# Forward pass of a hybrid convolution, retention and attention model

A Trainium2 kernel in Tile, and a series of changes to it. Each change is traced through the code, then its result is given.

The kernel keeps the residual stream feature-major in eight SBUF tiles `self.x[k]` of 128 features by 512 tokens and runs a gated convolution mixer, an FFN, a retention layer, an attention layer and two MLPs over it. Weights arrive in the order of `plan()` as units on the sync queue, are split into a high and a low `F32R` part, and are multiplied on TensorE as three products into PSUM tiles from `psm` and `psa`. Vector, scalar and GpSimd work that should run beside the matmuls is held as pieces in first-in, first-out lanes, from which `tick` takes pieces at each lane's rate and `flush` takes all that remain. RMS statistics are formed by `compact`, which sums squares over partitions with matmuls, then `rsqrt`, `diag` and `spread`. Tile supplies the semaphores from the order in which the code issues reads and writes, and gives out pool slots as earlier tiles are released.

## The inputs

The reference program's inputs, by name, type and shape:

~~~text
x: float32 [1, 512, 1024]
norm_mix_g: float32 [1, 1024]
w_in: float32 [1, 1024, 2560]
conv_a_w: float32 [1, 3, 512]
conv_b_w: float32 [1, 31, 512]
conv_b_b: float32 [1, 512]
ln_b_g: float32 [1, 512]
ln_b_b: float32 [1, 512]
w_out: float32 [1, 1024, 1024]
norm_ffn_g: float32 [1, 1024]
w_gate: float32 [1, 1024, 2816]
w_up: float32 [1, 1024, 2816]
conv_ffn_w: float32 [1, 3, 2816]
w_down: float32 [1, 2816, 1024]
norm_final_g: float32 [1024]
mix_norm_g_2: float32 [2, 1024]
ret_w_in_2: float32 [1, 1024, 6144]
ret_gn_g_2: float32 [1, 2048]
ret_w_out_2: float32 [1, 2048, 1024]
att_w_in_2: float32 [1, 1024, 3072]
att_rel_bias_2: float32 [1, 16, 320]
att_w_out_2: float32 [1, 1024, 1024]
mlp_norm_g_2: float32 [2, 1024]
mlp_w1_2: float32 [2, 1024, 4096]
mlp_w2_2: float32 [2, 4096, 1024]
final_norm_g_2: float32 [1024]
~~~

## The kernel

This version passes the check below. Parts that the changes do not touch are left out, as marked.

~~~python
from collections import deque
from contextlib import ExitStack
import concourse.bass as bass
import concourse.tile as tile
from concourse import mybir
F32 = mybir.dt.float32
F32R = mybir.dt.float32r
AF = mybir.ActivationFunctionType
ALU = mybir.AluOpType
PSUM = bass.MemoryType.PSUM
P = 128
S = 512
D = 1024
KD = D // P
NB = S // P
FF_GROUPS = ((0, 8), (8, 8), (16, 6))
MLP_GROUPS = ((0, 8), (8, 8), (16, 8), (24, 8))
NEG = -1.0e30
ST = (13, 19)
WU = 10
W1, SPL, PL, SQ = 4, (0, 1, 4, 6), (), 2
YD = 8
LN = (16, 0, 8, 3)
LS, LP = 3, 0
N0, N1, R1, R2 = 14, 0, 1.76, 1.5
def fm(name, k0, nk, m):
    return (name, tuple((k0 + k, m * P, P) for k in range(nk)))
def fm2(name, k0, nk, m):
    return (name, tuple((k0 + k, mm * P, P) for mm in (m, m + 1) for k in range(nk)))
def tm(name, k0, nk, c0, w):
    return (name, tuple((k0 + k, c0, w) for k in range(nk)))
MIX_ORDER = [m for i in range(4) for m in (16 + i, 12 + i)]
MIX_ORDER += [m for i in range(4) for m in (8 + i, i)]
MIX_ORDER += [4 + i for i in range(4)]
def grouped(up, down):
    out = list(up[0])
    for g in range(len(down)):
        nxt = up[g + 1] if g + 1 < len(up) else []
        out += nxt[:2] + list(down[g]) + nxt[2:]
    return out
def ffn_units():
    up = [[fm(n, 0, 8, f) for f in range(f0, f0 + nf) for n in ("w_gate", "w_up")] for f0, nf in FF_GROUPS]
    down = [[fm("w_down", f0, nf, m) for m in range(8)] for f0, nf in FF_GROUPS]
    return grouped(up, down)
def mlp_units(l):
    up = [[fm(f"w1_{l}", 0, 8, f) for f in range(f0, f0 + nf)] for f0, nf in MLP_GROUPS]
    down = [[fm(f"w2_{l}", f0, nf, m) for m in range(8)] for f0, nf in MLP_GROUPS]
    return grouped(up, down)
def ret_units():
    out = []
    wo = lambda h: [fm2("ret_out", 4 * h, 4, m) for m in range(0, 8, 2)]
    for h in range(4):
        out += [tm("ret_in", 2 * k, 2, 2048 + 512 * h, 512) for k in range(4)]
        out += [fm("ret_in", 0, 8, m) for m in (2 * h, 2 * h + 1, 8 + 2 * h, 9 + 2 * h)]
        if 0 < h < 3:
            out += wo(h - 1)
        out += [fm("ret_in", 0, 8, 32 + 4 * h + e) for e in range(4)]
    return out + wo(2) + wo(3)
def att_units():
    out = []
    for c in range(2):
        out += [tm("att_in", 2 * k, 2, 2048 + 512 * c, 512) for k in range(4)]
    for p in range(8):
        out += [fm("att_in", 0, 8, p), fm("att_in", 0, 8, 8 + p)]
    for k in range(0, 8, 4):
        out += [fm2("att_out", k, 4, m) for m in range(0, 8, 2)]
    return out
def plan():
    u = [fm("w_in", 0, 8, m) for m in MIX_ORDER]
    u += [fm2("w_out", k, 4, m) for k in (0, 4) for m in range(0, 8, 2)]
    u += ffn_units()
    u += ret_units() + mlp_units(0)
    u += att_units() + mlp_units(1)
    return u
def unit_cols(u):
    return sum(w for _, _, w in u[1])
def vec_layout():
    cols, at = {}, 0
    for name, n in (("norm_mix", 8), ("conv_a", 12), ("conv_b", 124), ("conv_bb", 4), ("ln_g", 4), ("ln_b", 4),
                    ("norm_ffn", 8), ("conv_f", 66), ("norm_fin", 8), ("mix2_0", 8), ("mix2_1", 8), ("gn", 16),
                    ("mlpn_0", 8), ("mlpn_1", 8), ("fin2", 8)):
        cols[name] = at
        at += n
    return cols, at
VEC, NVEC = vec_layout()
class Kern:
    def __init__(self, ctx, tc, wts, xT, vec, cst, dec, bias, out, stop=None):
# ... lines 88 to 90 left out
        pool = lambda name, bufs, **k: ctx.enter_context(tc.tile_pool(name=name, bufs=bufs, **k))
        self.cpool = pool("const", 1)
        self.xpool = pool("x", 1)
        self.hpool = pool("h", 1)
        self.rawp = pool("raw", 4)
        self.spl = pool("spl", 4)
        self.tmp = pool("tmp", 2)
        self.psm = pool("psm", 4, space=PSUM)
        self.psa = pool("psa", 4, space=PSUM)
        self.units = plan()
        self.off = [0]
# ... lines 102 to 112 left out
    def load_unit(self):
        u = self.n_dma
        cols = unit_cols(self.units[u])
        t = self.rawp.tile([P, 1024], F32, tag="raw", name="raw")
        src = self.wts[self.off[u]:self.off[u + 1]].rearrange("(p c) -> p c", c=cols)
        self.nc.sync.dma_start(out=t[:, :cols], in_=src)
        self.raw[u] = t
        self.n_dma += 1
    def split_half(self):
# ... lines 122 to 125 left out
        if h == 0:
            hi = self.spl.tile([P, 1024], F32R, tag="whi", name="whi")
            lo = self.spl.tile([P, 1024], F32R, tag="wlo", name="wlo")
# ... lines 129 to 136 left out
    def split_to(self, n):
        while self.n_split < min(n, 2 * len(self.units)):
            self.split_half()
    def unit(self, spec):
        u = self.n_used
        assert self.units[u] == spec, (u, self.units[u], spec)
        self.n_used += 1
        self.split_to(2 * (u + self.ahead))
        return self.split_t[u]
    def acc3(self, ps, wh, wl, xh, xl, first, last):
        mm = self.nc.tensor.matmul
        mm(ps, wh, xh, start=first, stop=False)
        mm(ps, wl, xh, start=False, stop=False)
        mm(ps, wh, xl, start=False, stop=last)
    def job(self, spec, ops, mids=None):
        hi, lo = self.unit(spec)
        ps = self.psm.tile([P, S], F32, tag="mm", name="mm")
        nk = len(spec[1])
        for k in range(nk):
            if mids and k in mids:
                mids[k]()
            w = slice(k * P, (k + 1) * P)
            self.acc3(ps, hi[:, w], lo[:, w], ops[k][0], ops[k][1], k == 0, k == nk - 1)
            self.tick()
        return ps
    def pair(self, specs, ops, mids=None):
        step = 0
        ws = [self.unit(s) for s in specs]
        pss = [self.psm.tile([P, S], F32, tag="mm", name="mm") for _ in specs]
# ... lines 166 to 176 left out
    def half_pair(self, spec, ops, evac):
        hi, lo = self.unit(spec)
        nk = len(spec[1]) // 2
        for j in range(2):
            ps = self.psm.tile([P, S], F32, tag="mm", name="mm")
            for k in range(nk):
                w = slice((j * nk + k) * P, (j * nk + k + 1) * P)
                self.acc3(ps, hi[:, w], lo[:, w], ops[k][0], ops[k][1], k == 0, k == nk - 1)
                self.tick()
            evac(spec[1][j * nk][1] // P, ps)
    def quad(self, specs, ops, evac):
        ws = [self.unit(s) for s in specs]
        pss = [self.psa.tile([P, S], F32, tag="aux", name="aux")]
        pss += [self.psm.tile([P, S], F32, tag="mm", name="mm") for _ in range(3)]
        for k in range(4):
            for j in range(4):
                hi, lo = ws[j // 2]
                w = slice(((j % 2) * 4 + k) * P, ((j % 2) * 4 + k + 1) * P)
                self.acc3(pss[j], hi[:, w], lo[:, w], ops[k][0], ops[k][1], k == 0, k == 3)
                self.tick()
        for j in range(4):
            evac(specs[j // 2][1][(j % 2) * 4][1] // P, pss[j])
    def token_major(self, spec, ops):
        mm = self.nc.tensor.matmul
        pss = [self.psa.tile([P, S], F32, tag="aux", name="aux")]
        pss += [self.psm.tile([P, S], F32, tag="mm", name="mm") for _ in range(NB - 1)]
        for k2 in range(4):
            hi, lo = self.unit(spec(k2))
            for i in range(NB):
                for j in range(2):
# ... lines 207 to 209 left out
                    mm(pss[i], ops[k][0][:, t], hi[:, w], start=k == 0, stop=False)
                    mm(pss[i], ops[k][0][:, t], lo[:, w], start=False, stop=False)
                    mm(pss[i], ops[k][1][:, t], hi[:, w], start=False, stop=k == KD - 1)
                    self.tick()
        return pss
    def beside(self, pieces, rate=None, lane=0):
        while len(self.lanes) <= lane:
            self.lanes.append([deque(), 1.0, 0.0])
        self.lanes[lane][0].extend(pieces)
        if rate is not None:
            self.lanes[lane][1] = rate
    def tick(self):
        self.ticks += 1
        if self.ticks % 4 == 1 and self.n_split < 2 * (self.n_used + self.ahead):
            self.split_to(self.n_split + 1)
        for lane in self.lanes:
            lane[2] = lane[2] + lane[1] if lane[0] else 0.0
            while lane[0] and lane[2] >= 1.0:
                lane[0].popleft()()
                lane[2] -= 1.0
    def flush(self):
        while any(lane[0] for lane in self.lanes):
            for lane in self.lanes:
                if lane[0]:
                    lane[0].popleft()()
    def v(self, name, i):
        c = VEC[name] + i
        return self.vec[:, c:c + 1]
    def t512(self, tag, dt=F32, pool=None, cols=S):
        return (pool or self.tmp).tile([P, cols], dt, tag=tag, name=tag)
    def hilo(self, tag, src, pool, cols=S):
        hi = pool.tile([P, cols], F32R, tag=tag + "h", name=tag + "h")
        lo = pool.tile([P, cols], F32R, tag=tag + "l", name=tag + "l")
        self.nc.scalar.copy(hi, src)
        self.nc.vector.tensor_tensor(lo, src, hi.bitcast(F32), ALU.subtract)
        return hi, lo
    def begin_norm(self, gain, gain2=None):
        self.ng, self.ng2 = gain, gain2
        self.preload(AF.Sqrt)
        self.ops = [None] * KD
        self.sq = {}
    def norm_tile(self, k):
        self.norm_operand(k)
        self.norm_square(k)
    def norm_operand(self, k):
        nc = self.nc
        hi = self.hpool.tile([P, S], F32R, tag=f"hh{k}", name=f"hh{k}")
        lo = self.hpool.tile([P, S], F32R, tag=f"hl{k}", name=f"hl{k}")
        x = self.x[k]
        nc.scalar.activation(hi, x, AF.Copy, scale=self.ng(k))
        nc.vector.scalar_tensor_tensor(lo, x, self.ng(k), hi.bitcast(F32), op0=ALU.mult, op1=ALU.subtract)
        self.ops[k] = (hi, lo)
    def norm_square(self, k):
        x = self.x[k]
        for j, g in enumerate((None, self.ng2) if self.ng2 else (None,)):
            self.square(j, k, x, 1.0 if g is None else g(k))
    def square(self, j, k, x, scale):
        if k == 0:
            sq = self.t512("rs", pool=self.hpool) if j else self.t512("acc", pool=self.cpool)
            self.sq[j] = [sq]
        else:
            sq = self.t512("sq")
        self.nc.scalar.activation(sq, x, AF.Square, scale=scale)
        if k == KD - 1 and self.last_apart:
            self.sq[j].append(sq)
        elif k:
            self.sum_eng.tensor_tensor(self.sq[j][0], self.sq[j][0], sq, ALU.add)
    def compact(self, tiles, value):
        ps = self.psa.tile([P, S], F32, tag="aux", name="aux")
        for b in range(NB):
            for i, t in enumerate(tiles):
                self.nc.tensor.matmul(ps[:, b:b + 1], t[:, b * P:(b + 1) * P], value,
                                      start=i == 0, stop=i == len(tiles) - 1)
        return ps[:, :NB]
    def rsqrt(self, var, eps, tag):
        nc = self.nc
        n = var.shape[-1]
        small = lambda t: self.tmp.tile([P, NB], F32, tag=t, name=t)[:, :n]
        v, s, r0, t = small("rq_v"), small("rq_s"), small("rq_r"), small("rq_t")
        r = self.tmp.tile([P, NB], F32, tag=tag, name=tag)[:, :n]
        if eps is None:
            v = var
        else:
            nc.vector.tensor_scalar(v, var, eps, None, op0=ALU.add)
        nc.scalar.activation(s, v, AF.Sqrt)
        nc.vector.reciprocal(r0, s)
        nc.vector.tensor_tensor(t, r0, r0, ALU.mult)
        nc.vector.tensor_tensor(t, t, v, ALU.mult)
        nc.vector.tensor_scalar(t, t, -0.5, 1.5, op0=ALU.mult, op1=ALU.add)
        nc.vector.tensor_tensor(r, r0, t, ALU.mult)
        return r
    def diag(self, r):
        dg = self.t512("sq")
        for b in range(NB):
            self.nc.vector.tensor_scalar(dg[:, b * P:(b + 1) * P], self.ident, r[:, b:b + 1], None, op0=ALU.mult)
        return dg
    def spread(self, dg):
        ps = self.psa.tile([P, S], F32, tag="aux", name="aux")
        self.nc.tensor.matmul(ps, self.ones, dg, start=True, stop=True)
        return ps
    def preload(self, func):
        t = self.tmp.tile([P, 1], F32, tag="pre", name="pre")
        self.nc.scalar.activation(t, self.one, func)
    def stat1(self, then=None):
        self.r1 = self.rsqrt(self.compact(self.sq[0], self.avg), 1e-6, "r1")
        if then is not None:
            self.preload(then)
        self.rc = self.r1
        self.dg = self.diag(self.rc)
    def stat2(self):
        self.rs = self.t512("rs", pool=self.hpool)
        self.nc.scalar.copy(self.rs, self.spread(self.dg))
    def warm_up(self):
        z = self.t512("sq")
        self.nc.vector.memset(z, 0.0)
        z = z.bitcast(mybir.dt.bfloat16)
        ps = self.psa.tile([P, S], F32, tag="aux", name="aux")
        for i in range(WU):
            self.nc.tensor.matmul(ps, z[:, :P], z[:, :S], start=True, stop=True)
    def start(self):
        nc = self.nc
        self.x = [self.xpool.tile([P, S], F32, tag=f"x{k}", name=f"x{k}") for k in range(KD)]
        self.vec = self.cpool.tile([P, NVEC], F32, tag="vec", name="vec")
        self.csb = self.cpool.tile([P, 2 * P + 1], F32, tag="csb", name="csb")
        self.one = self.cpool.tile([P, 1], F32, tag="one", name="one")
        nc.vector.memset(self.one, 1.0)
        nc.scalar.dma_start(out=self.vec, in_=self.vecd)
        self.warm_up()
        self.ident = self.csb[:, 0:P]
        self.ones = self.csb[:, P:2 * P]
        self.avg = self.csb[:, 2 * P:2 * P + 1]
        for k in range(KD):
            nc.sync.dma_start(out=self.x[k], in_=self.xT[k * P:(k + 1) * P, :])
            if k in (0, W1):
                self.load_unit()
            if k == 1:
                nc.scalar.dma_start(out=self.csb, in_=self.cst[:, 0:2 * P + 1])
        self.begin_norm(lambda k: self.v("norm_mix", k))
        for k in range(KD):
            self.norm_operand(k)
            if k in SPL:
                self.lo_pool = SPL.index(k) in PL
                self.split_half()
                self.lo_pool = False
            if k >= SQ:
                self.first_square(k - SQ)
        for k in range(KD - SQ, KD):
            self.first_square(k)
    def first_square(self, k):
        nc = self.nc
        if k == 0:
            self.sq[0] = [self.t512("acc", pool=self.cpool)]
        acc = self.sq[0][0]
        sq = self.t512("sq") if k else acc
        nc.gpsimd.tensor_tensor(sq, self.x[k], self.x[k], ALU.mult)
        if k:
            nc.vector.tensor_tensor(acc, acc, sq, ALU.add)
    def add_x(self, m, ps, final):
        self.nc.vector.tensor_tensor(self.x[m], ps, self.x[m], ALU.add)
        if final:
            self.norm_tile(m)
    def conv(self, out, src, name, stride, i, taps, n, acc, bias=None):
        eng = self.nc.vector
        def tap(t):
            w = self.v(name, t * stride + i)
            s = src[:, t:t + S]
            if t == 0:
                if bias is None:
                    self.nc.scalar.activation(acc, s, AF.Copy, scale=w)
                else:
                    eng.tensor_scalar(acc, s, w, bias, op0=ALU.mult, op1=ALU.add)
            else:
                eng.scalar_tensor_tensor(out if t == taps - 1 else acc, s, w, acc, op0=ALU.mult, op1=ALU.add)
        return [(lambda t=t: tap(t)) for t in range(taps)]
    def mixer(self):
        nc, tc = self.nc, self.tc
        with ExitStack() as ctx:
            mp = ctx.enter_context(tc.tile_pool(name="mix1", bufs=1))
            tp = ctx.enter_context(tc.tile_pool(name="mix2", bufs=2))
            up = [self.t512(f"up{i}", pool=mp, cols=S + 30) for i in range(4)]
            ap = [self.t512(f"ap{i}", pool=mp, cols=S + 2) for i in range(4)]
            uc = [self.t512(f"uc{i}", pool=mp) for i in range(4)]
            for t in up:
                nc.gpsimd.memset(t[:, 0:15], 0.0)
                nc.gpsimd.memset(t[:, S + 15:S + 30], 0.0)
            for t in ap:
                nc.gpsimd.memset(t[:, 0:1], 0.0)
                nc.gpsimd.memset(t[:, S + 1:S + 2], 0.0)
            ca = [None] * 4
            taps = {}
            yop = [None] * 8
            st = {}
            def ln_sum():
                while self.lanes[1][0]:
                    self.lanes[1][0].popleft()()
                a = st["sum"] = self.t512("cp", pool=tp)
                b = self.t512("cp", pool=tp)
                nc.vector.tensor_tensor(a, uc[0], uc[1], ALU.add)
                nc.vector.tensor_tensor(b, uc[2], uc[3], ALU.add)
                nc.vector.tensor_tensor(a, a, b, ALU.add)
            def ln_sub():
                self.preload(AF.Sqrt)
                ps = self.spread(st["sum"])
                for i in range(4):
                    nc.vector.scalar_tensor_tensor(uc[i], ps, -1.0 / 512, uc[i], op0=ALU.mult, op1=ALU.add)
                    nc.scalar.activation(up[i][:, 0:S], uc[i], AF.Square, scale=2.0 ** 0.5)
                    if i % 2:
                        nc.vector.tensor_tensor(up[i][:, 0:S], up[i][:, 0:S], up[i - 1][:, 0:S], ALU.add)
            def ln_var():
                r = self.rsqrt(self.compact([t[:, 0:S] for t in up[1::2]], self.avg), 1e-5, "lr")
                st["d"] = self.diag(r)
                self.preload(AF.Silu)
                if LS: self.split_to(2 * (self.n_used + LS))
            def ln_out():
                while self.lanes[2][0]:
                    self.lanes[2][0].popleft()()
                ps = self.spread(st["d"])
                ys = []
                def first(i):
                    t = self.t512("gt", pool=tp)
                    nc.vector.tensor_tensor(t, uc[i], ps, ALU.mult)
                    y = self.t512("sg", pool=tp)
                    nc.scalar.activation(y, t, AF.Silu, scale=self.v("ln_g", i), bias=self.v("ln_b", i))
                    ys.append(y)
                first(0)
                for i in range(4):
                    if i < 3:
                        first(i + 1)
                    yop[4 + i] = self.hilo(f"yb{i}", ys[i], mp)
            def ev_gate(i, ps):
                t = self.t512("gt", pool=tp)
                nc.vector.tensor_tensor(t, ps, self.rs, ALU.mult)
                sg = self.t512("sg", pool=tp)
                nc.scalar.activation(sg, t, AF.Sigmoid)
                s2 = self.t512("s2", pool=tp)
                nc.vector.tensor_tensor(s2, sg, self.rs, ALU.mult)
                return s2
            def ev_val(i, ps, s2):
                nc.vector.tensor_tensor(up[i][:, 15:15 + S], ps, s2, ALU.mult)
                if i == 0:
                    def tap(t):
                        w = self.v("conv_b", t * 4 + i)
                        pr = uc[i] if t == 0 else self.t512("cp", pool=tp)
                        bias = self.v("conv_bb", i) if t == 0 else 0.0
                        nc.scalar.activation(pr, up[i][:, t:t + S], AF.Identity, scale=w, bias=bias)
                        if t:
                            nc.gpsimd.tensor_tensor(uc[i], uc[i], pr, ALU.add)
                    self.beside([(lambda t=t: tap(t)) for t in range(31)], 0.35, 1)
                    return
                cst = {}
                def first(half):
                    cst[half] = self.psa.tile([P, S], F32, tag="aux", name="aux")
                    if half == 0:
                        nc.vector.tensor_scalar(cst[0], up[i][:, 0:S], self.v("conv_b", i), self.v("conv_bb", i),
                                                op0=ALU.mult, op1=ALU.add)
                    else:
                        nc.vector.tensor_scalar(cst[1], up[i][:, 1:1 + S], self.v("conv_b", 4 + i), None, op0=ALU.mult)
                def dtap(t):
                    acc = cst[t % 2] if i == 1 else cst[0]
                    out = uc[i] if t >= 29 and (t == 30 or i == 1) else acc
                    nc.vector.scalar_tensor_tensor(out, up[i][:, t:t + S], self.v("conv_b", t * 4 + i), acc,
                                                   op0=ALU.mult, op1=ALU.add)
                def dlast():
                    nc.vector.scalar_tensor_tensor(cst[0], up[i][:, 30:30 + S], self.v("conv_b", 120 + i), cst[0],
                                                   op0=ALU.mult, op1=ALU.add)
                    nc.vector.tensor_tensor(uc[i], cst[0], uc[i], ALU.add)
                if i == 1:
                    self.beside([lambda: first(0), lambda: first(1)] + [(lambda t=t: dtap(t)) for t in range(2, 30)] + [dlast],
                                0.86, 0)
                    return
                taps[i] = [lambda: first(0)] + [(lambda t=t: dtap(t)) for t in range(1, 31)]
                if i == 3:
                    self.beside([f for p in zip(taps[2], taps[3]) for f in p], 0.86, 0)
                    nop = [lambda: None]
                    self.beside([ln_sum] + nop * LN[0] + [ln_sub] + nop * LN[2] + [ln_var]
                                + nop * LN[3] + [ln_out], 0.86, 0)
            def ev_cg(i, ps):
                t2 = self.t512("s2", pool=tp)
                nc.vector.tensor_tensor(t2, ps, rs2, ALU.mult)
                return t2
            def ev_ah(i, ps, t2):
                nc.vector.tensor_tensor(ap[i][:, 1:1 + S], ps, t2, ALU.mult)
                acc = self.t512("ca", pool=tp)
                ca[i] = ap[i][:, 0:S]
                for f in self.conv(acc, ap[i], "conv_a", 4, i, 3, S, acc):
                    f()
                nc.vector.tensor_tensor(ca[i], acc, self.rs, ALU.mult)
            def ev_bg(i, ps):
                y = self.t512("gt", pool=tp)
                nc.vector.tensor_tensor(y, ps, ca[i], ALU.mult)
                def parts():
                    yop[i] = self.hilo(f"ya{i}", y, mp)
                self.beside([lambda: None] * YD + [parts], 1.0, 2)
            spec = lambda j: fm("w_in", 0, 8, MIX_ORDER[j])
            mid = {ST[0]: lambda: self.stat1(AF.Sigmoid), ST[1]: self.stat2}
            pa, pb = self.pair((spec(0), spec(1)), self.ops, mid)
            self.lo_pool = True
# ... lines 507 to 530 left out
            for m in range(0, 8, 2):
                self.half_pair(fm2("w_out", 0, 4, m), yop[:4], lambda mm, ps: self.add_x(mm, ps, False))
            self.flush()
            self.begin_norm(lambda k: self.v("norm_ffn", k))
            self.quad([fm2("w_out", 4, 4, m) for m in (0, 2)], yop[4:], lambda mm, ps: self.add_x(mm, ps, True))
            for m in (4, 6):
                self.half_pair(fm2("w_out", 4, 4, m), yop[4:], lambda mm, ps: self.add_x(mm, ps, True))
    def ffn(self):
        self.lo_pool = False
        nc, tc = self.nc, self.tc
        with ExitStack() as ctx:
            yp = ctx.enter_context(tc.tile_pool(name="ffy", bufs=10))
            tp = ctx.enter_context(tc.tile_pool(name="fft", bufs=2))
# ... lines 544 to 547 left out
            def ev(f, pg, pu):
                gp = gpads[f % 2]
                nc.vector.tensor_tensor(gp[:, 1:1 + S], pg, self.rs, ALU.mult)
                acc = self.t512("cf", pool=tp)
                for c in self.conv(acc, gp, "conv_f", 22, f, 3, S, acc):
                    c()
                sg = self.t512("sf", pool=tp)
                nc.scalar.activation(sg, acc, AF.Silu)
                vv = self.t512("vf", pool=tp)
                nc.vector.tensor_tensor(vv, pu, self.rs, ALU.mult)
# ... lines 558 to 561 left out
            g2 = self.cpool.tile([P, 8], F32, tag="g2", name="g2")
# ... lines 563 to 565 left out
            def upjobs(fs):
                for f in fs:
                    a = self.job(fm("w_gate", 0, 8, f), ops)
                    b = self.job(fm("w_up", 0, 8, f), ops)
                    ys[f] = ev(f, a, b)
# ... lines 571 to 589 left out
    def retention(self):
        nc, tc = self.nc, self.tc
        with ExitStack() as ctx:
            rp = ctx.enter_context(tc.tile_pool(name="ret1", bufs=1))
            tp = ctx.enter_context(tc.tile_pool(name="ret2", bufs=4))
# ... lines 595 to 601 left out
            def load_dec(h):
                decs[h] = self.t512("dec", pool=rp, cols=S + P)
                nc.sync.dma_start(out=decs[h], in_=self.dec[h])
            load_dec(0)
            def both():
                r1 = self.rsqrt(self.compact(self.sq[0], self.avg), 1e-6, "r1")
                var2 = self.tmp.tile([P, NB], F32, tag="var2", name="var2")
# ... lines 609 to 612 left out
                rc = rp.tile([P, NB], F32, tag="rc", name="rc")
# ... lines 614 to 618 left out
            def both2():
                self.stat2()
                nc.vector.tensor_tensor(cs, cs, self.rs, ALU.mult)
                nc.vector.tensor_tensor(sn, sn, self.rs, ALU.mult)
            def both3():
                r1b = self.t512("o0", pool=rp)
                nc.scalar.copy(r1b, self.spread(self.dg1))
                self.beside([(lambda k=k: nc.vector.scalar_tensor_tensor(
                    self.x[k], self.x[k], self.v("norm_fin", k), r1b, op0=ALU.mult, op1=ALU.mult)) for k in range(KD)], 0.3)
# ... lines 628 to 641 left out
            def scores(h, b):
# ... lines 643 to 645 left out
                ps = self.psa.tile([P, S], F32, tag="aux", name="aux")
# ... lines 647 to 657 left out
            def outs(h, i):
                ps = self.psa.tile([P, S], F32, tag="aux", name="aux")
# ... lines 660 to 669 left out
                s6 = tp.tile([P, 6], F32, tag="s6", name="s6")
                nc.vector.bn_stats(s6, o)
                if i == 0:
                    st["mv"] = tp.tile([P, NB, 2], F32, tag="mv", name="mv")
                nc.vector.bn_aggr(st["mv"][:, i, :], s6)
                st["o", i] = o
            def normed(h):
                mv = st["mv"]
                r = self.rsqrt(mv[:, :, 1], 1e-6, "gr")
                for i in range(NB):
                    o = st["o", i]
                    nc.vector.tensor_scalar(o, o, mv[:, i, 0:1], r[:, i:i + 1], op0=ALU.subtract, op1=ALU.mult)
            def trans(h, e):
                ps = self.psa.tile([P, S], F32, tag="aux", name="aux")
                for i in range(NB):
                    nc.tensor.transpose(ps[:, i * P:(i + 1) * P], st["o", i][:, e * P:(e + 1) * P], self.ident)
                y = self.t512("t", pool=tp)
                nc.vector.scalar_tensor_tensor(y, ps, self.v("gn", 4 * h + e), st["g", e], op0=ALU.mult, op1=ALU.mult)
                st["y", h, e] = self.hilo(f"y{e}" if h < 3 else f"v{e}", y, rp)
            def ev_g(e, ps):
                t = self.t512("t", pool=tp)
                nc.vector.tensor_tensor(t, ps, self.rs, ALU.mult)
                g = self.t512(f"g{e}", pool=rp)
                nc.scalar.activation(g, t, AF.Silu)
                st["g", e] = g
            def wout(h, final):
                yo = [st["y", h, e] for e in range(4)]
                for m in range(0, 8, 2):
                    self.half_pair(fm2("ret_out", 4 * h, 4, m), yo, lambda mm, ps: self.add_x(mm, ps, final))
            nop = [lambda: None]
            def spaced(fs, n):
                return [x for f in fs for x in [f] + nop * n]
# ... lines 702 to 738 left out
    def attention(self):
        nc, tc = self.nc, self.tc
        with ExitStack() as ctx:
            p1 = ctx.enter_context(tc.tile_pool(name="att1", bufs=1))
            p2 = ctx.enter_context(tc.tile_pool(name="att2", bufs=2))
# ... lines 744 to 748 left out
            def ev_v(c, vps):
                for i in range(NB):
                    vh = self.t512(f"v{c}{i}h", F32R, p1)
                    vl = self.t512(f"v{c}{i}l", F32R, p1)
                    r = self.rc[:, i:i + 1]
                    nc.scalar.activation(vh, vps[i], AF.Copy, scale=r)
                    nc.vector.scalar_tensor_tensor(vl, vps[i], r, vh.bitcast(F32), op0=ALU.mult, op1=ALU.subtract)
                    st["v", c, i] = (vh, vl)
            def ev_qk(ps, tag, sc):
                t = self.t512("qkt", pool=p1)
                nc.vector.scalar_tensor_tensor(t, ps, sc, self.rs, op0=ALU.mult, op1=ALU.mult)
                return self.hilo(tag, t, p2)
            def load_bias(h):
                if h >= 16:
                    return
                t = self.t512("bias", pool=p2)
                nc.sync.dma_start(out=t, in_=self.bias[h])
                nc.gpsimd.memset(t[0:64, S - 64:S], NEG)
                st["b", h] = t
            def score(h, b):
# ... lines 769 to 771 left out
                if b == 0:
                    st["mx", h] = p2.tile([P, NB], F32, tag="mx", name="mx")
# ... lines 774 to 776 left out
                ps = self.psa.tile([P, S], F32, tag="aux", name="aux")
# ... lines 778 to 786 left out
                if b == 0:
                    st["sm", h] = p2.tile([P, NB], F32, tag="sm", name="sm")
# ... lines 789 to 792 left out
            def scale(h):
                rr = p2.tile([P, NB], F32, tag="rr", name="rr")
                nc.vector.reciprocal(rr, st.pop(("sm", h)))
                for b, s in enumerate(st["s", h]):
                    nc.vector.tensor_scalar(s, s, rr[:, b:b + 1], None, op0=ALU.mult)
            def trans(h, jb):
                sb = st["s", h]
                ps = self.psa.tile([P, S], F32, tag="aux", name="aux")
# ... lines 801 to 813 left out
            def pv(h, jb):
                pr = h // 2
                c, cc = pr // 4, (pr % 4) * P
                if jb == 0:
                    st["po"] = self.psa.tile([P, S], F32, tag="aux", name="aux")
# ... lines 819 to 832 left out
            def slot(h):
                sc = [(lambda b=b: score(h, b)) for b in range(NB)] if h < 16 else nop * 4
                if h == 0:
                    return sc + nop * 4 + [lambda: scale(0)]
                tr = [(lambda b=b: trans(h - 1, b)) for b in range(NB)]
                pvs = [(lambda b=b: pv(h - 1, b)) for b in range(NB)]
                sl = [lambda: scale(h)] if h < 16 else nop
                return [sc[0], tr[0], sc[1], tr[1], sc[2], tr[2], tr[3], sc[3], nop[0], pvs[0], pvs[1], pvs[2]] + sl + [pvs[3]]
            nop = [lambda: None]
            vspec = lambda c: lambda k2: tm("att_in", 2 * k2, 2, 2048 + 512 * c, 512)
            a = self.token_major(vspec(0), ops)
            self.stat1(AF.Exp)
            ev_v(0, a)
            load_bias(0)
# ... lines 847 to 851 left out
            for p in range(8):
# ... lines 853 to 855 left out
                st["k", p] = ev_qk(b, "k", 1.0)
                self.beside(nop * (N0 if p == 0 else N1) + slot(2 * p) + slot(2 * p + 1), R1 if p < 7 else R2)
            self.beside(slot(16))
            half = lambda k, m, final: self.half_pair(fm2("att_out", k, 4, m), [st["o", p] for p in range(k, k + 4)],
                                                      lambda mm, ps: self.add_x(mm, ps, final))
            for m in range(0, 8, 2):
                half(0, m, False)
# ... lines 863 to 867 left out
    def mlp(self, l, nxt):
        nc, tc = self.nc, self.tc
        with ExitStack() as ctx:
            yp = ctx.enter_context(tc.tile_pool(name="mly", bufs=11))
            tp = ctx.enter_context(tc.tile_pool(name="mlt", bufs=2))
            ops = self.ops
            ys = {}
            def ev(f, ps):
                t = self.t512("mt", pool=tp)
                nc.vector.tensor_tensor(t, ps, self.rs, ALU.mult)
                y = self.t512("my", pool=tp)
                nc.vector.scalar_tensor_tensor(y, t, 0.0, t, op0=ALU.max, op1=ALU.mult)
                ys[f] = self.hilo("y", y, yp)
            def upjobs(fs):
                for f in fs:
                    ev(f, self.job(fm(f"w1_{l}", 0, 8, f), ops))
            w1 = lambda f: fm(f"w1_{l}", 0, 8, f)
            a, b = self.pair((w1(0), w1(1)), ops)
            c = self.job(w1(2), ops, {1: self.stat1, 7: self.stat2})
            ev(0, a)
            ev(1, b)
            ev(2, c)
            upjobs(range(3, 8))
            for gi, (f0, nf) in enumerate(MLP_GROUPS):
                last = gi == len(MLP_GROUPS) - 1
                if not last:
                    upjobs(range(f0 + 8, f0 + 10))
                elif nxt is not None:
                    self.begin_norm(nxt)
                yo = [ys.pop(f) for f in range(f0, f0 + nf)]
                for m in range(8):
                    ps = self.job(fm(f"w2_{l}", f0, nf, m), yo)
                    if last and nxt is None:
                        self.final_tile(m, ps)
                    else:
                        self.add_x(m, ps, last)
                if not last:
                    upjobs(range(f0 + 10, f0 + 16))
    def final_tile(self, m, ps):
        nc = self.nc
        x = self.x[m]
        nc.vector.tensor_tensor(x, ps, x, ALU.add)
        if m == 0:
            self.sq, self.xg = {}, []
            self.last_apart = True
        self.square(0, m, x, 1.0)
        xg = self.t512(f"hh{m}", pool=self.hpool)
        nc.vector.tensor_scalar(xg, x, self.v("fin2", m), None, op0=ALU.mult)
        self.xg.append(xg)
    def finish(self):
        nc = self.nc
        acc, sq = self.sq[0]
        tiles = {}
        def turn(pool, tag, b, c):
            ps = tiles[b, c] = pool.tile([P, S], F32, tag=tag, name=tag)
            for j in range(NB):
                nc.tensor.transpose(ps[:, j * P:(j + 1) * P], self.xg[NB * c + j][:, b * P:(b + 1) * P], self.ident)
        first = self.compact([acc], self.avg)
        for b in range(2):
            turn(self.psm, "mm", b, 0)
        second = self.compact([sq], self.avg)
        v = self.tmp.tile([P, NB], F32, tag="mv", name="mv")
        nc.vector.tensor_scalar(v, first, 1e-6, None, op0=ALU.add)
        nc.vector.tensor_tensor(v, second, v, ALU.add)
        r = self.rsqrt(v, None, "r1")
        for b in range(2, NB):
            turn(self.psm, "mm", b, 0)
        for b in range(NB):
            turn(self.psa, "aux", b, 1)
        for i, (c, b) in enumerate((c, b) for c in range(2) for b in range(NB)):
            o = self.t512(f"hl{NB * c + b}", pool=self.hpool)
            rb = r[:, b:b + 1]
            if i % 2:
                nc.scalar.activation(o, tiles[b, c], AF.Copy, scale=rb)
            else:
                nc.vector.tensor_scalar(o, tiles[b, c], rb, None, op0=ALU.mult)
            (nc.scalar if i % 2 else nc.sync).dma_start(out=self.out[b * P:(b + 1) * P, c * S:(c + 1) * S], in_=o)
    def dump(self):
        for k in range(KD):
            self.nc.sync.dma_start(out=self.out[k * P:(k + 1) * P, :], in_=self.x[k])
    def build(self):
        steps = [self.start, self.mixer, self.ffn, self.retention,
                 lambda: self.mlp(0, lambda k: self.v("mix2_1", k)),
                 self.attention, lambda: self.mlp(1, None), self.finish]
        for i, f in enumerate(steps):
            f()
            if self.stop == i:
                self.dump()
                return
def pack(inputs, np):
    a = {k: np.asarray(v) for k, v in inputs.items()}
    w = {"w_in": a["w_in"][0], "w_out": a["w_out"][0], "w_gate": a["w_gate"][0], "w_up": a["w_up"][0],
         "w_down": a["w_down"][0], "ret_in": a["ret_w_in_2"][0], "ret_out": a["ret_w_out_2"][0],
# ... lines 961 to 966 left out
    for name, panels in units:
        cols = [w[name][r * P:(r + 1) * P, c:c + n] for r, c, n in panels]
        parts.append(np.concatenate(cols, axis=1).reshape(-1))
    wts = np.concatenate(parts)
    col = lambda v: v.reshape(-1, P).T
    taps = lambda v: np.concatenate([col(r) for r in v], axis=1)
    vec = np.concatenate([
        col(a["norm_mix_g"][0]), taps(a["conv_a_w"][0]), taps(a["conv_b_w"][0]), col(a["conv_b_b"][0]),
        col(a["ln_b_g"][0]), col(a["ln_b_b"][0]), col(a["norm_ffn_g"][0]), taps(a["conv_ffn_w"][0]),
        col(a["norm_final_g"]), col(a["mix_norm_g_2"][0]), col(a["mix_norm_g_2"][1]), col(a["ret_gn_g_2"][0]),
        col(a["mlp_norm_g_2"][0]), col(a["mlp_norm_g_2"][1]), col(a["final_norm_g_2"])], axis=1)
    half = P
    inv = np.exp(-np.log(10000.0) * np.arange(half) / half)
    ang = (np.arange(S, dtype=np.float32)[None, :] * inv.astype(np.float32)[:, None]).astype(np.float64)
    cst = np.concatenate([np.eye(P), np.ones((P, P)), np.full((P, 1), 1.0 / D), np.cos(ang), np.sin(ang)],
                         axis=1).astype(np.float32)
    lg = np.log1p(-np.exp2(-5.0 - np.arange(4.0)))
    p = np.arange(P)[:, None]
    i = np.arange(-P, S)[None, :]
    ok = (i >= 0) & (i // 64 >= p // 64)
    dec = np.where(ok[None], np.exp(lg[:, None, None] * np.abs(i - p)[None]) / 16.0, 0.0).astype(np.float32)
    idx = np.clip(np.arange(S)[None, :] - 384 - p + 256, 0, a["att_rel_bias_2"].shape[-1] - 1)
    bias = a["att_rel_bias_2"][0][:, idx]
    xT = a["x"][0].T
    return [np.ascontiguousarray(t) for t in (wts, xT, vec, cst, dec, bias)]
def build(nc, arrays, stop=None):
    args = []
    for name, t in zip(("wts", "xT", "vec", "cst", "dec", "bias"), arrays):
        args.append(nc.dram_tensor(f"in_{name}_dram", t.shape, F32, kind="ExternalInput").ap())
    out = nc.dram_tensor("out_0_dram", (S, D) if stop is None else (D, S), F32, kind="ExternalOutput").ap()
    with tile.TileContext(nc) as tc, ExitStack() as ctx:
        with tc.manual_schedule():
            Kern(ctx, tc, *args, out, stop=stop).build()
def kernel(**inputs):
    import numpy as np
    import concourse.bacc as bacc
    from concourse.bass_utils import run_bass_kernel_spmd
    arrays = pack(inputs, np)
    nc = bacc.Bacc("TRN2", target_bir_lowering=False, num_devices=1)
    build(nc, arrays)
    names = [f"in_{n}_dram" for n in ("wts", "xT", "vec", "cst", "dec", "bias")]
    r = run_bass_kernel_spmd(nc, [dict(zip(names, arrays))], core_ids=[0])
    out = r.results[0]["out_0_dram"]
    return out.reshape(1, S, D)
~~~

## The check

Each version is built for the chip and then run in the instruction-level simulator with its race detector on. The run must end, and the outputs must be finite and agree with the reference within bounds. A version can fail by a data race (a PSUM bank conflict among them), a semaphore race, a deadlock, NaN or inf, wrong values, a read of memory that it has not written, or a refusal by the build. The simulator fills memory that was never written with NaN and refuses most reads of bytes that still belong to an earlier tile. Tile gives a tile its slot at its first write; tiles of one tag take their slots in the order in which the code first writes them, while other ready work may be reordered; a deadlock over slots is found when the kernel is built.

## Change 1, to the kernel above

~~~diff
--- before.py
+++ after.py
@@ -18,9 +18,9 @@
 NEG = -1.0e30
 ST = (13, 19)
 WU = 10
-W1, SPL, PL, SQ = 4, (0, 1, 4, 6), (), 2
+W1, SPL, PL, SQ = 3, (0, 1, 3, 5), (), 1
 YD = 8
-LN = (16, 0, 8, 3)
+LN = (12, 0, 7, 4)
 LS, LP = 3, 0
 N0, N1, R1, R2 = 14, 0, 1.76, 1.5
 def fm(name, k0, nk, m):
@@ -454,7 +454,7 @@
                         nc.scalar.activation(pr, up[i][:, t:t + S], AF.Identity, scale=w, bias=bias)
                         if t:
                             nc.gpsimd.tensor_tensor(uc[i], uc[i], pr, ALU.add)
-                    self.beside([(lambda t=t: tap(t)) for t in range(31)], 0.35, 1)
+                    self.beside([(lambda t=t: tap(t)) for t in range(31)], 0.38, 1)
                     return
                 cst = {}
                 def first(half):
@@ -475,14 +475,14 @@
                     nc.vector.tensor_tensor(uc[i], cst[0], uc[i], ALU.add)
                 if i == 1:
                     self.beside([lambda: first(0), lambda: first(1)] + [(lambda t=t: dtap(t)) for t in range(2, 30)] + [dlast],
-                                0.86, 0)
+                                0.83, 0)
                     return
                 taps[i] = [lambda: first(0)] + [(lambda t=t: dtap(t)) for t in range(1, 31)]
                 if i == 3:
-                    self.beside([f for p in zip(taps[2], taps[3]) for f in p], 0.86, 0)
+                    self.beside([f for p in zip(taps[2], taps[3]) for f in p], 0.83, 0)
                     nop = [lambda: None]
                     self.beside([ln_sum] + nop * LN[0] + [ln_sub] + nop * LN[2] + [ln_var]
-                                + nop * LN[3] + [ln_out], 0.86, 0)
+                                + nop * LN[3] + [ln_out], 0.83, 0)
             def ev_cg(i, ps):
                 t2 = self.t512("s2", pool=tp)
                 nc.vector.tensor_tensor(t2, ps, rs2, ALU.mult)
~~~

The change retunes the schedule constants W1, SPL, SQ and LN and the rates of lanes 0 and 1 in the mixer. Two things are to be checked: whether every half that `start` splits at the SPL positions belongs to a unit `load_unit` has already loaded, and whether `ln_sum` reads `uc` only after all taps, with `ln_var`'s `split_to` fitting the `whi` and `wlo` slots.

In `start` the first loop calls `load_unit` at `k in (0, W1)`, now k = 0 and k = 3, and ends before `begin_norm`. Two calls load units 0 and 1. `SPL` has four entries, so `split_half` runs four times in the second loop. `split_to` counts two halves per unit, so unit 0 is split at k = 0 and 1 and unit 1 at k = 3 and 5. Both loads are issued before any split. With `SQ` = 1, `first_square` takes 0 to 6 inside the loop and 7 after it.

`ln_sum` begins with `while self.lanes[1][0]:`, which issues what is left of the 31 taps of `uc[0]`. Lane 0 is one deque: 31 pieces for `uc[1]`, 62 for `uc[2]` and `uc[3]`, then `ln_sum`, at any rate.

`ln_var` asks for `2 * (self.n_used + LS)` halves. Beside a unit in `job` or `half_pair`, units n_used−1 to n_used+2 are alive, four tiles per tag against four `spl` slots. An older unit's matmuls need only halves and operands issued earlier, so its slot comes free.

Verdict: it passes the check.

Result: the version passed the check.

## Change 2, on top of change 1

~~~diff
--- before.py
+++ after.py
@@ -908,40 +908,16 @@
         x = self.x[m]
         nc.vector.tensor_tensor(x, ps, x, ALU.add)
         if m == 0:
-            self.sq, self.xg = {}, []
+            self.sq = {}
             self.last_apart = True
         self.square(0, m, x, 1.0)
-        xg = self.t512(f"hh{m}", pool=self.hpool)
-        nc.vector.tensor_scalar(xg, x, self.v("fin2", m), None, op0=ALU.mult)
-        self.xg.append(xg)
     def finish(self):
         nc = self.nc
-        acc, sq = self.sq[0]
-        tiles = {}
-        def turn(pool, tag, b, c):
-            ps = tiles[b, c] = pool.tile([P, S], F32, tag=tag, name=tag)
-            for j in range(NB):
-                nc.tensor.transpose(ps[:, j * P:(j + 1) * P], self.xg[NB * c + j][:, b * P:(b + 1) * P], self.ident)
-        first = self.compact([acc], self.avg)
-        for b in range(2):
-            turn(self.psm, "mm", b, 0)
-        second = self.compact([sq], self.avg)
-        v = self.tmp.tile([P, NB], F32, tag="mv", name="mv")
-        nc.vector.tensor_scalar(v, first, 1e-6, None, op0=ALU.add)
-        nc.vector.tensor_tensor(v, second, v, ALU.add)
-        r = self.rsqrt(v, None, "r1")
-        for b in range(2, NB):
-            turn(self.psm, "mm", b, 0)
-        for b in range(NB):
-            turn(self.psa, "aux", b, 1)
-        for i, (c, b) in enumerate((c, b) for c in range(2) for b in range(NB)):
-            o = self.t512(f"hl{NB * c + b}", pool=self.hpool)
-            rb = r[:, b:b + 1]
-            if i % 2:
-                nc.scalar.activation(o, tiles[b, c], AF.Copy, scale=rb)
-            else:
-                nc.vector.tensor_scalar(o, tiles[b, c], rb, None, op0=ALU.mult)
-            (nc.scalar if i % 2 else nc.sync).dma_start(out=self.out[b * P:(b + 1) * P, c * S:(c + 1) * S], in_=o)
+        self.stat1()
+        ps = self.spread(self.dg)
+        for k in range(KD):
+            nc.vector.scalar_tensor_tensor(self.x[k], self.x[k], self.v("fin2", k), ps, op0=ALU.mult, op1=ALU.mult)
+            (nc.sync if k % 2 else nc.scalar).dma_start(out=self.out[k * P:(k + 1) * P, :], in_=self.x[k])
     def dump(self):
         for k in range(KD):
             self.nc.sync.dma_start(out=self.out[k * P:(k + 1) * P, :], in_=self.x[k])
@@ -993,7 +969,7 @@
     args = []
     for name, t in zip(("wts", "xT", "vec", "cst", "dec", "bias"), arrays):
         args.append(nc.dram_tensor(f"in_{name}_dram", t.shape, F32, kind="ExternalInput").ap())
-    out = nc.dram_tensor("out_0_dram", (S, D) if stop is None else (D, S), F32, kind="ExternalOutput").ap()
+    out = nc.dram_tensor("out_0_dram", (D, S), F32, kind="ExternalOutput").ap()
     with tile.TileContext(nc) as tc, ExitStack() as ctx:
         with tc.manual_schedule():
             Kern(ctx, tc, *args, out, stop=stop).build()
@@ -1007,4 +983,4 @@
     names = [f"in_{n}_dram" for n in ("wts", "xT", "vec", "cst", "dec", "bias")]
     r = run_bass_kernel_spmd(nc, [dict(zip(names, arrays))], core_ids=[0])
     out = r.results[0]["out_0_dram"]
-    return out.reshape(1, S, D)
+    return np.ascontiguousarray(out.T).reshape(1, S, D)
~~~

The change drops the final transposes, scales `self.x` in place by `fin2` and the spread statistic, stores the output feature-major and transposes it on the host. Two things are to be checked: whether `compact` sums both tiles of `self.sq[0]` correctly in every column of one PSUM bank, and whether the rows `finish` writes to `out` match the `(D, S)` declaration and the `out.T` in `kernel`.

`final_tile` calls `square` for m = 0 to 7 with `self.last_apart` true: tile 0 is squared into `acc`, tiles 1 to 6 are added to it, and tile 7 is appended, so `self.sq[0]` holds two tiles. `compact` issues two matmuls for each of four columns, `start` on the first only. By the Trainium skill's PSUM page, a starting matmul clears the written bits of the whole bank but no data, and sets those of its own column. The second matmul therefore adds to the first, and the next column's start leaves finished sums intact. `stat1` adds 1e-6, and `spread` repeats the result on all 128 partitions over 512 tokens.

`self.x[k]` holds features k·128 to k·128+127, as loaded from `xT`, and `finish` multiplies it in place with one PSUM input, `ps`. Each tile goes to `self.out[k * P:(k + 1) * P, :]`; eight blocks of 128 rows by 512 columns fill `(D, S)`. `out.T` is 512 by 1024, token-major, and the reshape only adds the leading axis. Tile orders each store after the write of its tile.

Verdict: it passes the check.

Result: the version passed the check.

## Change 3, on top of change 2

~~~diff
--- before.py
+++ after.py
@@ -287,10 +287,7 @@
         small = lambda t: self.tmp.tile([P, NB], F32, tag=t, name=t)[:, :n]
         v, s, r0, t = small("rq_v"), small("rq_s"), small("rq_r"), small("rq_t")
         r = self.tmp.tile([P, NB], F32, tag=tag, name=tag)[:, :n]
-        if eps is None:
-            v = var
-        else:
-            nc.vector.tensor_scalar(v, var, eps, None, op0=ALU.add)
+        nc.vector.tensor_scalar(v, var, eps, None, op0=ALU.add)
         nc.scalar.activation(s, v, AF.Sqrt)
         nc.vector.reciprocal(r0, s)
         nc.vector.tensor_tensor(t, r0, r0, ALU.mult)
@@ -983,4 +980,4 @@
     names = [f"in_{n}_dram" for n in ("wts", "xT", "vec", "cst", "dec", "bias")]
     r = run_bass_kernel_spmd(nc, [dict(zip(names, arrays))], core_ids=[0])
     out = r.results[0]["out_0_dram"]
-    return np.ascontiguousarray(out.T).reshape(1, S, D)
+    return out.reshape(1, S, D)
~~~

The change makes `rsqrt` always add `eps` to `var`, and returns `out.reshape(1, S, D)` from `kernel` in place of the reshaped transpose. Two things are to be checked: whether every remaining caller of `rsqrt` passes a number as `eps`, and whether `out_0_dram`, as `finish` writes it, holds its elements in the token-major order that the reshape reads.

The printed calls of `rsqrt` are in `stat1` and `both` with 1e-6, `ln_var` with 1e-5 and `normed` with 1e-6. `finish` in the version it starts from goes through `self.stat1()`, so no printed caller passes `None`. For a number, the line that remains is the branch that was taken before, and this place holds.

`out_0_dram` is declared `(D, S)`, 1024 rows of 512. `finish` stores `self.x[k]` to `self.out[k * P:(k + 1) * P, :]`, and row p of that tile is feature k·128+p with the tokens along it. Feature d of token s therefore lies at flat index 512·d + s. `out.reshape(1, S, D)` moves nothing and raises nothing, since both shapes hold 524288 elements. It reads token s, feature d at flat index 1024·s + d.

Position (0, 1, 0) takes index 1024, which is feature 2 of token 0 where feature 0 of token 1 belongs. The two indices agree only where 1023·s = 511·d, that is at the first and the last element. All other positions return another feature's or token's value, finite but wrong.

Verdict: it gives wrong values.

Result: the version gave wrong values.

~~~text
output 0 (1, 512, 1024): relative error 1.414e+00 (under 2e-2 is asked for); farthest at (0, 206, 214): 2.8340768814086914 for -4.330667018890381
~~~
